# A change to a kernel

A Trainium2 kernel in raw Bass. Each change is traced through the code before it is run; then its result is given, and at the end why.

## The inputs

From the reference program:

~~~python
D_MODEL = 1024
BATCH = 1
SEQ = 512
DEPTH = 2
HEAD_DIM = 64
Q_BLOCK = 128
ROPE_THETA = 10000.0
NORM_EPS = 1e-6
A_HEADS = 8
A_KV_HEADS = 2
IDX_HEADS = 4
IDX_DIM = 64
DSA_TOPK = 256
B_HEADS = 8
B_KV_HEADS = 2
SWA_WINDOW = 128
C_HEADS = 8
C_KV_HEADS = 2
CMP_STRIDE = 16
CMP_LEN = 2 * CMP_STRIDE
CMP_HIDDEN = 128
SLC_BLOCK = 64
SLC_TOPN = 16
NSA_WINDOW = 512
D_HEADS = 8
Q_LORA = 256
KV_LORA = 128
NOPE_DIM = 64
ROPE_DIM = 32
V_DIM = 64
N_EVEN = (DEPTH + 1) // 2
N_ODD = DEPTH // 2
AB_SPLITS = (A_HEADS * HEAD_DIM, A_KV_HEADS * HEAD_DIM, A_KV_HEADS * HEAD_DIM, IDX_HEADS * IDX_DIM, IDX_DIM, IDX_HEADS, A_HEADS * HEAD_DIM, B_HEADS * HEAD_DIM, B_KV_HEADS * HEAD_DIM, B_KV_HEADS * HEAD_DIM, B_HEADS * HEAD_DIM)
AB_COLS = sum(AB_SPLITS)
AB_WIDTH = (A_HEADS + B_HEADS) * HEAD_DIM
CD_SPLITS = (C_HEADS * HEAD_DIM,) + (C_KV_HEADS * HEAD_DIM,) * 6 + (C_HEADS * 3, C_HEADS * HEAD_DIM, Q_LORA, KV_LORA, ROPE_DIM, D_HEADS * V_DIM)
DEPTH_2 = 4
N_MOD = 6
def setup_inputs(seed=0):
    out = dict(first_inputs(seed))
    for name, value in second_inputs(seed + 1).items():
        if name != "x":
            out[name + "_2"] = value
    return out
def setup_inputs(seed=0):
    import zlib
    import numpy as np
    out = dict(_drawn_inputs(seed))
    spreads = {}
    factors = {}
    for name, (base, spread) in spreads.items():
        noise = np.random.default_rng([zlib.crc32(name.encode()), seed]).standard_normal(out[name].shape)
        drawn = base * np.exp(spread * noise) if base else spread * noise
        out[name] = jnp.asarray(drawn.astype(out[name].dtype))
    for name, factor in factors.items():
        out[name] = (out[name] * factor).astype(out[name].dtype)
    return out
~~~

## The kernel

This version passes the check below. Parts that the changes do not touch are left out, as marked.

~~~python
from contextlib import ExitStack
import numpy as np
import concourse.bass as bass
from concourse import mybir
F32 = mybir.dt.float32
BF16 = mybir.dt.bfloat16
ALU = mybir.AluOpType
ACT = mybir.ActivationFunctionType
AX = mybir.AxisListType.X
P = 128
D = 1024
KD = D // P
S = 512
C = 256
ST = S // P
HD = 64
# ... lines 17 to 21 left out
BANK = 512
PROJ_BANKS = 6
TOPK = S // 4
CMP_STRIDE, CMP_LEN, CMP_HID = 16, 32, 128
CMP_HALF = CMP_LEN // 2
NCMP = S // CMP_STRIDE - 1
GRID = 64
ROWS = S // GRID
WIN = 16
TAPS = 31
# ... lines 32 to 34 left out
GW = 256
# ... lines 36 to 52 left out
    out, at = np.zeros((n, n), np.float32), 0
# ... lines 54 to 63 left out
    spread = np.zeros((P, tiles, P), np.float32)
# ... lines 65 to 93 left out
    pairs = np.zeros((P, P), np.float32)
# ... lines 95 to 102 left out
    sel = np.zeros((32, GRID, GRID), np.float32)
    for u in range(2 * WIN - 1):
        sel[u] = inside & (jk - cq + WIN - 1 == u)
    sel[31] = np.where(inside, 0.0, NEG)
# ... lines 107 to 109 left out
    scale = 1.0 / np.sqrt(np.float64(GW * S))
# ... lines 111 to 126 left out
IN_SHAPES = {
    "x": (KD, P, S), "ctx": (KD, P, C), "vectors": (P, NVEC), "sinks": (P, SINKS),
    "ab_in": (D, 2948), "ab_out": (D, D), "cd_in": (D, 2744), "cd_out": (D, D),
    "cmp_w1": (2, CMP_LEN * HD, CMP_HID), "cmp_w2": (2, CMP_HID, HD), "uq": (256, 768), "ukv": (128, 1024),
    "ada_w": (4, D, 6 * D), "mlp_w1": (4, D, FF), "mlp_w2": (4, FF, D), "at_qkv": (D, 1536), "at_o": (D, D),
# ... lines 132 to 138 stand in the diff
    ctx = ExitStack()
    with ctx:
        def sb(name, shape, dt=F32):
            return ctx.enter_context(nc.sbuf_tensor(name, shape, dt))
        def sem(name):
            return ctx.enter_context(nc.semaphore(name))
        ARENA = 24960
        X = sb("X", [P, KD, S])
        H = sb("H", [P, KD, S])
# ... lines 148 to 150 left out
        arena = sb("arena", [P, ARENA + 2 * BANK])
        partial = arena[:, ARENA:ARENA + 2 * BANK].rearrange("p (v n) -> p v n", v=2)
        ident = sb("ident", [P, P])
        identb = sb("identb", [P, P], BF16)
        half_select = sb("half_select", [P, 2, P], BF16)
        mean_d = sb("mean_d", [P, P])
# ... lines 157 to 165 left out
        sd = sb("sd", [P, S])
        rstd = sb("rstd", [P, S])
        eps = sb("eps", [P, 1])[:, :]
        q_diagonal = sd[:, :].rearrange("p (b n) -> p b n", b=Q_BUFS)
        psum = ctx.enter_context(nc.psum_tensor("psum", [P, 8 * BANK], F32))
        def bank(b, n=BANK, at=0):
            return psum[:, b * BANK + at:b * BANK + at + n]
# ... lines 173 to 176 left out
        def reserve(n, at=None):
            if at is not None:
                top[0] = at
            a = arena[:, top[0]:top[0] + n]
            top[0] += n
            assert top[0] <= ARENA, top[0]
            return a
        stage_of = {e: sem(f"{e}_stage") for e in ("pe", "act", "dve", "pool")}
        act_steps, dve_steps, pool_steps = sem("act_steps"), sem("dve_steps"), sem("pool_steps")
        inputs_in, tables_in = sem("inputs_in"), sem("tables_in")
        weights_in = [sem(f"weights_in{i}") for i in range(RING)]
        tile_ready, act_took, dve_took = sem("tile_ready"), sem("act_took"), sem("dve_took")
        ada_summed, ada_ready, ada_taken = sem("ada_summed"), sem("ada_ready"), sem("ada_taken")
        squares_ready, mean_ready, sd_ready = sem("squares_ready"), sem("mean_ready"), sem("sd_ready")
        square_read, scaled_ready, norm_ready = sem("square_read"), sem("scaled_ready"), sem("norm_ready")
        centred, sumsq_ready = sem("centred"), sem("sumsq_ready")
        spread_ready, yn_ready, swap_ready = sem("spread_ready"), sem("yn_ready"), sem("swap_ready")
        cos_ready, rope_done = sem("cos_ready"), sem("rope_done")
        scores_ready, negmax_ready, probs_ready = sem("scores_ready"), sem("negmax_ready"), sem("probs_ready")
        exp_done, turned = sem("exp_done"), sem("turned")
        copied = sem("copied")
        o_ready, o_taken = sem("o_ready"), sem("o_taken")
        pv_done = sem("pv_done")
        bias_in, bias_used = [sem("bias_in0"), sem("bias_in1")], sem("bias_used")
# ... lines 201 to 206 stand in the diff
        stages, blocks = [], []
        def block(view, upper=None):
            shape = view.shape
# ... lines 210 to 222 left out
        def next_ada():
            if not ada_left:
                return None
            layer, j = ada_left.pop(0)
            b = block(dram["ada_w"][layer, :, 512 * j:512 * j + 512].rearrange("(k p) n -> p k n", p=P))
            return b, layer, j
        def stage(kind, **kw):
            kw["kind"] = kind
            kw.setdefault("loads", [])
            stages.append(kw)
            return kw
        def wide(src, tiles_of, k=KD, cols=512, width=None, **kw):
            total = width or src.shape[1]
            groups_ = []
            for c0 in range(0, total, cols):
                c1 = min(total, c0 + cols)
                b = block(src[:, c0:c1].rearrange("(k p) n -> p k n", p=P))
                groups_.append([b, (c0, c1)])
                a = next_ada()
                groups_[-1].append(a)
            st = stage("project", groups=[], **kw)
            for b, (c0, c1), a in groups_:
                st["groups"].append((b, tiles_of(b, c0, c1), a))
            return st
        def t_tile(b, k, col, width, act, n, taker, op, dst, arg=None, part=0, tile=None):
# ... lines 248 to 250 left out
        def n_tile(b, k, col, width, act, tt, taker, op, dst, arg=None):
# ... lines 252 to 254 left out
        def norm(src, dst, n, gain, shift=None, sq=None):
# ... lines 256 to 261 left out
        WORK = 7680
        work = reserve(6144)
# ... lines 264 to 287 left out
        def headnorm(tiles, n, consts, rows, parts, swap=None, cos=None, sin=None, wk=None):
# ... lines 289 to 291 left out
        headnorm([(QA[:, t], V("qa_g")) for t in range(4)] + [(KA[:, 0], V("ka_g")), (KI[:, 0], V("ki_g"))]
                 + [(QB[:, t], V("qb_g")) for t in range(4)] + [(KB[:, 0], V("kb_g"))]
                 + [(QI[:, t], None) for t in range(2)],
                 S, pair_constants, PAIR_ROWS, P, swap_t, cos_t, sin_t, work)
        stage("dsa", wk=work)
        def causal(qt):
# ... lines 298 to 305 stand in the diff
                        units=2 * n // P, gate=gate, sink=sink, clamp=clamp, bias=bias, krows=krows, split=split)
        passes = []
        for t in range(4):
            passes.append(attn_pass(
# ... lines 310 to 323 left out
        work = reserve(6144)
# ... lines 325 to 331 left out
        GH = reserve(2 * ST * 12).rearrange("p (e t n) -> p e t n", e=2, t=ST)
# ... lines 333 to 380 left out
        passes = []
# ... lines 382 to 420 left out
        passes = []
# ... lines 422 to 426 left out
        attention(passes, work, 512)
        wide(dram["cd_out"], lambda b, c0, c1: residual_tiles(b, c0, c1, X, H, S, None))
        while ada_left:
            stage("project", groups=[(None, [], next_ada())])
        def mod(layer, chunk, v):
# ... lines 432 to 438 stand in the diff
            start_ada(layer + 1) if layer < 3 else None
            top[0] = 0
            hid = reserve(32 * S).rearrange("p (t s) -> p t s", s=S)
            hidc = reserve(32 * C).rearrange("p (t s) -> p t s", s=C) if with_ctx else None
            def up(b, c0, c1):
                out = []
                out += [t_tile(b, KD, P * j, P, H, S, "act", "relu2", hid[:, c0 // P + j]) for j in range(4)]
# ... lines 446 to 459 stand in the diff
        prep(0, True)
        norm(X, H, S, sg(0, 0), mod(0, 0, 0), sq=low_arena)
        norm(CX, CH, C, sg(0, 1), mod(0, 0, 1))
        top[0] = 0
        work = reserve(WORK)
        rope_t = reserve(2 * S + P)
        hn_t = reserve(PAIR_TILES * (PAIR_ROWS + P))
        Q = reserve(8 * S).rearrange("p (t s) -> p t s", s=S)
# ... lines 468 to 473 stand in the diff
                out += [t_tile(b, KD, P * j, P, H, S, "act", "copy", Q[:, c0 // P + j]) for j in range(4)]
                out += [t_tile(b, KD, P * j, P, CH, C, "act", "copy", QX[:, c0 // P + j]) for j in range(4)]
                return out
# ... lines 477 to 491 left out
        passes = []
# ... lines 493 to 498 left out
        for t in range(8):
            passes.append(attn_pass(
                lambda g, q0, q1, t=t: QX[:, t, q0:q1],
# ... lines 502 to 515 stand in the diff
        top[0] = 0
        work = reserve(7680)
# ... lines 518 to 526 stand in the diff
                if c0 < 1024:
                    out.append(t_tile(b, KD, P * j, P, H, S, "act", "scale", QN[:, c0 // P + j], 0.125))
                elif c0 < 2048:
                    kt = c0 // P - 8 + j
                    out.append(t_tile(b, KD, P * j, P, H, S, "act", "copy", KN[:, kt, 0:S]))
# ... lines 532 to 539 left out
        passes = []
# ... lines 541 to 550 left out
        norm(X, H, S, sg(0, 0), mod(2, 0, 0), sq=H)
# ... lines 552 to 556 left out
        work = reserve(4096)
# ... lines 558 to 563 left out
        stage("conv", U=U, CV=CV, sig=SIG, taps=work[:, 0:TAPS * P].rearrange("p (t n) -> p t n", t=TAPS))
        stage("layernorm", src=CV, dst=H, sq=SIG)
        wide(dram["pw2"], lambda b, c0, c1: [
# ... lines 567 to 584 stand in the diff
            for d2 in range(2):
                prs = []
                for tt in range(ST):
                    prs.append((FA[:, tt, g, d2 * P:d2 * P + P], dq[:, tt, 0:S]))
                    prs.append((FA[:, tt, g, GW + d2 * P:GW + d2 * P + P], dq[:, tt, S:2 * S]))
# ... lines 590 to 604 left out
        for s_, st in enumerate(stages):
# ... lines 606 to 613 left out
                for b, tiles, a in st["groups"]:
# ... lines 615 to 652 left out
            elif st["kind"] == "latnorm":
                n_squares += 3
        assert used == list(range(len(used))), used[:60]
        tables_before = []
# ... lines 657 to 663 stand in the diff
            st["sd0"], st["pe0"] = sd_count, misc_count
            sd_count += dict(norm=1, headnorm=2, latnorm=1, layernorm=1).get(st["kind"], 0)
            misc_count += dict(compress=7, rpb=16, layernorm=1).get(st["kind"], 0)
        def gate(eng, own, s):
# ... lines 668 to 672 left out
            if tables_before[s]:
                eng.wait_ge(tables_in, tables_before[s])
# ... lines 675 to 702 left out
        def attn_buffers(st):
            km = st["keys_max"]
            nb = 4 if km <= BANK else 2
            probs = [st["wk"][:, i * km:(i + 1) * km] for i in range(nb)]
            return probs, st["wk"][:, nb * km:nb * km + km // P * 4 * CHUNK].rearrange(
# ... lines 708 to 714 stand in the diff
                return None, HD * j, HD * j + HD
            return j % 2, P * (j // 2), P * (j // 2) + P
        def unit_keys(p, j):
# ... lines 718 to 721 left out
        def _(pe):
# ... lines 723 to 726 left out
            n = dict(block=0, ada=0, norm=0, sq=0, mean=0, spread=0, swap=0, unit=0, pair=0, pas=0, idx=0, down=0,
                     yn=0, rope=0, sumsq=0, misc=0, split=0)
            def weights(b):
                pe.wait_ge(weights_in[b % RING], landed[b])
            def modulation(a):
                layer, j = a[1], a[2]
                pe.wait_ge(ada_summed, n["ada"] + 1)
# ... lines 734 to 736 left out
                for v in range(vs):
                    for m in range(4):
                        last = nc.tensor.matmul(bank(7)[:, 2 * m + v:2 * m + v + 1], partial[:, v, P * m:P * m + P],
                                                ones[:, :], start=(v == 0 and m == 0), stop=(v == vs - 1 and m == 3),
                                                skip_group_check=True)
                last.then_inc(ada_ready, 1)
# ... lines 743 to 748 left out
            def project(st):
                waited = 0
                for b, tiles, a in st["groups"]:
                    if b is not None:
                        weights(b)
                    for t in tiles:
                        part, rows, cols = t.out
                        at = tiles_made[0] % PROJ_BANKS
                        if at in bank_freed:
# ... lines 758 to 765 stand in the diff
                                pe.wait_ge(norm_ready, st["norm_c"] + KD)
                            last = nc.tensor.matmul(out, lhs, rhs, start=(k == 0), stop=(k == len(t.pairs) - 1))
                        last.then_inc(tile_ready, 1)
                        tiles_made[0] += 1
                        taken[t.taker] += 1
                        bank_freed[at] = (act_took if t.taker == "act" else dve_took, taken[t.taker])
                    ride(a)
            def down(st):
                hid, hidc = st["hid"], st["hidc"]
                for half, kb, b, a in st["groups"]:
                    weights(b)
                    w = slot(b, KD)
                    for m in range(4):
# ... lines 779 to 782 left out
                        for k in range(KD):
                            if half == 0 and m == 0:
                                kt = KD * kb + k
                                pe.wait_ge(act_took, st["hid_done"][kt if hidc is None else 8 * (kt // 4) + 4 + kt % 4])
                            last = nc.tensor.matmul(bank(m), w[:, k, P * m:P * m + P], hid[:, KD * kb + k, :],
                                                    start=(kb == 0 and k == 0), stop=(kb == 3 and k == KD - 1))
                        if hidc is not None:
                            for k in range(KD):
                                last = nc.tensor.matmul(bank(4 + m // 2, C, C * (m % 2)), w[:, k, P * m:P * m + P],
                                                        hidc[:, KD * kb + k, :], start=(kb == 0 and k == 0 and m % 2 == 0),
                                                        stop=(kb == 3 and k == KD - 1), skip_group_check=True)
                        if kb == 3 or m == 3:
                            last.then_inc(tile_ready, 1)
                            tiles_made[0] += 1
                        if kb == 3:
                            taken["dve"] += 1
                            bank_freed[m] = bank_freed[4 + m // 2] = (dve_took, taken["dve"])
                    ride(a)
# ... lines 801 to 811 stand in the diff
                    pe.wait_ge(squares_ready, n["sq"] + k + 1)
                    last = nc.tensor.matmul(bank(6, st["n"]), mean_d[:, :], st["dst"][:, k, 0:st["n"]],
                                            start=(k == 0), stop=(k == KD - 1))
                last.then_inc(mean_ready, 1)
                n["sq"] += KD
            def headnorm(st):
                N, parts, rows = st["n"], st["parts"], st["rows"]
                normed = [t for t in st["tiles"] if t[1] is not None]
                sqb = st["wk"][:, 0:2 * S].rearrange("p (b s) -> p b s", b=2)
                for i in range(len(normed)):
                    pe.wait_ge(squares_ready, n["sq"] + i + 1)
                    last = nc.tensor.matmul(bank(0, N)[0:rows], st["consts"](i)[0], sqb[0:parts, i % 2, 0:N],
                                            start=(i == 0), stop=(i == len(normed) - 1))
                    last.then_inc(square_read, 1)
# ... lines 826 to 840 left out
                    n["rope"] += len(st["tiles"])
# ... lines 842 to 854 left out
                nc.tensor.matmul(bank(3 + i % 2, N)[0:parts], st["swap"], src, start=True,
                                 stop=True).then_inc(swap_ready, 1)
# ... lines 857 to 936 left out
                        nc.tensor.matmul(bank(n["idx"] % 2, nk), QI[lo:lo + 64, h // 2, qt * P:qt * P + P],
                                         KI[lo:lo + 64, 0, 0:nk], start=True, stop=True).then_inc(idx_ready, 1)
                        n["idx"] += 1
            def compress(st):
                wk = st["wk"]
                F = wk[:, 0:4 * CMP_HALF * NCMP].rearrange("p (v l n) -> p v l n", v=2, l=CMP_HALF)
# ... lines 943 to 955 left out
                for v in range(2):
# ... lines 957 to 960 left out
                    for g in range(2):
# ... lines 962 to 964 left out
                        else:
                            last = nc.tensor.matmul(psum[0:NCMP, 3 * BANK + 64 * g:3 * BANK + 64 * g + 64],
                                                    hid[:, v, g, :], w2, start=(g == 0), stop=True, skip_group_check=True)
                    last.then_inc(misc_pe, 1)
                for half in range(2):
                    for g in range(2):
                        last = nc.tensor.matmul(bank(6)[HD * g:HD * g + HD, half * 12 * ST:(half + 1) * 12 * ST],
                                                ident[:, HD * half:HD * half + HD], GC[:, :, 12 * g:12 * g + 12],
                                                start=(half == 0), stop=True, skip_group_check=True)
                last.then_inc(misc_pe, 1)
                n["misc"] += 7
            def latnorm(st):
                sqb = st["wk"][:, 0:3 * S].rearrange("p (b s) -> p b s", b=3)
                for i in range(3):
                    pe.wait_ge(squares_ready, n["sq"] + i + 1)
                    last = nc.tensor.matmul(bank(0 if i < 2 else 1), mean_d[:, :], sqb[:, i, :], start=(i != 1),
                                            stop=(i != 0))
                last.then_inc(mean_ready, 1)
                n["sq"] += 3
# ... lines 984 to 990 stand in the diff
                        n["misc"] += 1
            def conv(st):
                for c in range(CONV_PE):
# ... lines 994 to 999 left out
            def layernorm(st):
                for k in range(KD):
                    last = nc.tensor.matmul(bank(0), mean_d[:, :], st["src"][:, k, :], start=(k == 0), stop=(k == KD - 1))
                last.then_inc(misc_pe, 1)
                n["misc"] += 1
                for k in range(KD):
                    pe.wait_ge(squares_ready, n["sq"] + k + 1)
                    last = nc.tensor.matmul(bank(1), mean_d[:, :], st["sq"][:, k, :], start=(k == 0), stop=(k == KD - 1))
                last.then_inc(mean_ready, 1)
                n["sq"] += KD
            work_of = dict(project=project, down=down, norm=norm_sum, headnorm=headnorm, attention=attention, dsa=dsa,
                           compress=compress, latnorm=latnorm, rpb=rpb, conv=conv, layernorm=layernorm)
            for s, st in enumerate(stages):
                if s == 0 or not (st["kind"] in ("norm", "down", "prep", "conv") or st.get("chases")):
# ... lines 1014 to 1021 stand in the diff
                pe.sem_inc(stage_of["pe"], 1)
        @nc_block.scalar
        def _(act):
            steps = [0]
            n = dict(tile=0, sq=0, mean=0, unit=0, read=0, scaled=0, idx=0, misc_pe=0, misc_act=0, norm=0, pv=0, normed=0)
            def step(ins):
                ins.then_inc(act_steps, 1)
                steps[0] += 1
            def settle():
# ... lines 1031 to 1036 stand in the diff
                    for t in tiles:
                        n["tile"] += 1
                        if t.taker != "act":
                            continue
                        act.wait_ge(tile_ready, n["tile"])
                        part, rows, cols = t.out
                        at = (n["tile"] - 1) % PROJ_BANKS * BANK
# ... lines 1044 to 1046 left out
                        elif t.op == "scale":
                            nc.scalar.activation(t.dst, src, ACT.Copy, scale=t.arg).then_inc(act_took, 1)
# ... lines 1049 to 1052 left out
                        elif t.op == "plus":
                            nc.scalar.activation(t.dst, src, ACT.Identity, bias=t.arg).then_inc(act_took, 1)
                        elif t.op == "sigmoidb":
                            nc.scalar.activation(t.dst, src, ACT.Sigmoid, bias=t.arg).then_inc(act_took, 1)
# ... lines 1057 to 1061 left out
                for dst, src in st.get("extra", []):
                    step(nc.scalar.activation(dst, src, ACT.Copy))
                if n["read"]:
                    act.wait_ge(act_took, n["read"])
            def down(st):
                n["tile"] += 14
# ... lines 1068 to 1080 stand in the diff
                        act.wait_ge(scaled_ready, n["scaled"] + k + 1)
                        nc.scalar.activation(st["dst"][:, k, 0:N], st["dst"][:, k, 0:N], ACT.Identity,
                                             bias=st["shift"](k)).then_inc(norm_ready, 1)
                    act.wait_ge(norm_ready, n["normed"])
                    n["scaled"] += KD
            def headnorm(st):
                N, parts, rows = st["n"], st["parts"], st["rows"]
                normed = [t for t in st["tiles"] if t[1] is not None]
                sqb = st["wk"][:, 0:2 * S].rearrange("p (b s) -> p b s", b=2)
                for i, (data, g) in enumerate(normed):
                    if i >= 2:
                        act.wait_ge(square_read, n["sq"] + i - 1)
                    nc.scalar.activation(sqb[0:parts, i % 2, 0:N], data, ACT.Square).then_inc(squares_ready, 1)
                n["sq"] += len(normed)
                act.wait_ge(square_read, n["sq"])
                nc.scalar.activation(st["wk"][0:rows, 2 * S:2 * S + N], bank(0, N)[0:rows], ACT.Sqrt,
                                     bias=eps[0:rows]).then_inc(sd_ready, 1)
            def attention(st):
                units = units_of(st)
                probs, turned_b = attn_buffers(st)
                d = depths(st)
                base, pv0 = n["unit"], n["pv"]
                def copy_turned(u):
                    pi, j = units[u]
                    p = st["passes"][pi]
                    a, b, nk = unit_keys(p, j)
                    rows, chunk = min(P, p["krows"]), u // 4
                    act.wait_ge(turned, base + u + 1)
                    if chunk >= 2:
                        act.wait_ge(pv_done, pv0 + chunk - 1)
                    t0 = (4 + (u % d["nt"])) * BANK
                    g, q0, q1 = unit_rows(p, j)
                    q0, q1 = q0 % CHUNK, (q1 - 1) % CHUNK + 1
                    if p["split"]:
                        src = psum[0:rows, t0:t0 + (b - a) * P].rearrange("p (t g s) -> p t g s", g=2, s=HD)
                        dst = turned_b[0:rows, chunk % 2, a:b, :, q0:q1]
                    else:
                        src = psum[0:rows, t0:t0 + (b - a) * P].rearrange("p (t s) -> p t s", s=P)
                        dst = turned_b[0:rows, chunk % 2, a:b, g, q0:q1]
                    nc.scalar.activation(dst, src, ACT.Copy).then_inc(copied, 1)
                U, lag = len(units), d["turn"]
                for u in range(U + lag):
                    if u < U:
                        pi, j = units[u]
                        p = st["passes"][pi]
                        a, b, nk = unit_keys(p, j)
                        act.wait_ge(negmax_ready, base + u + 1)
                        if u >= d["nb"]:
                            act.wait_ge(turned, base + u - d["nb"] + 1)
                        c = (base + u) % 8
                        if p["sink"] is not None:
                            step(nc.scalar.activation(small[:, 32 + c:33 + c], p["sink"], ACT.Exp, bias=small[:, c:c + 1]))
                        s0 = (u % d["nb"]) * d["wide"]
                        nc.scalar.activation(probs[u % d["nb"]][:, 0:nk], psum[:, s0:s0 + nk], ACT.Exp,
                                             bias=small[:, c:c + 1], accum_out=small[:, 8 + c:9 + c]).then_inc(exp_done, 1)
                    if u >= lag:
                        copy_turned(u - lag)
                n["unit"] += U
                n["pv"] += U // 4
                act.wait_ge(copied, n["unit"])
# ... lines 1141 to 1151 left out
            def compress(st):
# ... lines 1153 to 1158 left out
                nc.scalar.activation(KCT[:, 0:NCMP], bank(2, NCMP), ACT.Copy).then_inc(misc_act, 1)
                act.wait_ge(misc_pe, 6)
                nc.scalar.activation(VCN[0:NCMP, :], bank(3, P)[0:NCMP], ACT.Copy).then_inc(misc_act, 1)
# ... lines 1162 to 1165 left out
            def latnorm(st):
# ... lines 1167 to 1171 left out
                act.wait_ge(mean_ready, n["norm"])
                step(nc.scalar.activation(st["wk"][:, 3 * S:4 * S], bank(0), ACT.Sqrt, bias=eps, scale=float(D // 256)))
                nc.scalar.activation(st["wk"][:, 4 * S:5 * S], bank(1), ACT.Sqrt, bias=eps,
                                     scale=float(D // 128)).then_inc(sd_ready, 1)
            def rpb(st):
# ... lines 1177 to 1192 stand in the diff
                    for tap in range(TAPS):
                        if c >= 1:
                            act.wait_ge(taps_used, (c - 1) * TAPS + tap + 1)
                        nc.scalar.activation(st["taps"][:, tap, :], ident[:, :], ACT.Copy,
                                             scale=V("cv_w")[:, k * TAPS + tap:k * TAPS + tap + 1]).then_inc(taps_ready, 1)
# ... lines 1198 to 1201 left out
            def layernorm(st):
                for k in range(KD):
                    act.wait_ge(centred, k + 1)
                    nc.scalar.activation(st["sq"][:, k, :], st["src"][:, k, :], ACT.Square).then_inc(squares_ready, 1)
                n["norm"] += 1
                act.wait_ge(mean_ready, n["norm"])
                nc.scalar.activation(sd[:, :], bank(1), ACT.Sqrt, bias=eps).then_inc(sd_ready, 1)
                for k in range(KD):
                    act.wait_ge(scaled_ready, n["scaled"] + k + 1)
                    nc.scalar.activation(st["dst"][:, k, :], st["dst"][:, k, :], ACT.Silu, bias=V("cv_lnb")[:, k:k + 1],
                                         scale=V("cv_lng")[:, k:k + 1]).then_inc(norm_ready, 1)
                n["scaled"] += KD
                n["normed"] += KD
                act.wait_ge(norm_ready, n["normed"])
# ... lines 1216 to 1225 left out
            step(nc.scalar.activation(diagm[:, :], arena[:, 0:P], ACT.Copy))
            step(nc.scalar.activation(prevm[:, :], arena[:, P:2 * P], ACT.Copy))
            settle()
            act.sem_inc(inputs_in, 32)
# ... lines 1230 to 1238 stand in the diff
                if f:
                    f(st)
                settle()
                act.sem_inc(stage_of["act"], 1)
# ... lines 1243 to 1249 stand in the diff
            def settle():
                dve.wait_ge(dve_steps, steps[0])
            def chain(ins):
                step(ins)
                settle()
            pending = []
            def ride(a):
                if pending:
                    layer, j = pending.pop()[1:]
                    vs = ada_vectors(layer, j)
                    dve.wait_ge(ada_ready, n["ada"] + 1)
                    bias = V(f"ada_b{layer}")[:, 4 * j:4 * j + 4].unsqueeze(2).to_broadcast([P, 4, vs])
# ... lines 1262 to 1265 left out
                if a:
                    b, layer, j = a
# ... lines 1268 to 1271 left out
                    for k in range(KD):
                        for v in range(vs):
# ... lines 1274 to 1276 left out
                            else:
                                dve.wait_ge(dve_steps, steps[0] - vs + 1)
                                ins = nc.vector.scalar_tensor_tensor(partial[:, v, :], w[:, k, :], cond[:, k, v:v + 1],
# ... lines 1280 to 1290 left out
                for b, tiles, a in st["groups"]:
# ... lines 1292 to 1318 left out
            def down(st):
                for half, kb, b, a in st["groups"]:
                    if kb < 3:
                        n["tile"] += 1
                    else:
                        for m in range(4):
# ... lines 1325 to 1328 left out
                            ins = nc.vector.scalar_tensor_tensor(X[:, o, :], bank(m), st["gate"](o), X[:, o, :], ALU.mult,
                                                                 ALU.add)
                            if st["hidc"] is not None and m % 2:
                                for c in (m - 1, m):
                                    step(ins)
                                    ins = nc.vector.scalar_tensor_tensor(
# ... lines 1335 to 1338 left out
                dve.wait_ge(dve_took, n["took"])
                if n["ada"]:
                    dve.wait_ge(ada_taken, n["ada"])
# ... lines 1342 to 1351 stand in the diff
                    dve.wait_ge(norm_ready, st["norm0"] + KD)
                else:
                    n["scaled"] += KD
                    dve.wait_ge(scaled_ready, n["scaled"])
            def headnorm(st):
                N, parts, rows, wk = st["n"], st["parts"], st["rows"], st["wk"]
# ... lines 1358 to 1360 left out
                dve.wait_ge(sd_ready, n["sd"] + 1)
                nc.vector.reciprocal(wk[0:rows, 3 * S:3 * S + N], wk[0:rows, 2 * S:2 * S + N]).then_inc(sd_ready, 1)
                n["sd"] += 2
                T = len(st["tiles"])
                rope = st["swap"] is not None
                def scale(i):
# ... lines 1367 to 1369 left out
                    dve.wait_ge(spread_ready, n["spread"] + 1)
# ... lines 1371 to 1414 left out
                        chain(nc.vector.tensor_tensor(psum[:, s0:s0 + S], psum[:, s0:s0 + S], p["bias"](j), ALU.add))
# ... lines 1416 to 1442 left out
                        nc.vector.tensor_scalar(pb, pb, by, p["gate"](j), ALU.mult, ALU.mult).then_inc(probs_ready, 1)
# ... lines 1444 to 1453 left out
                        nc.vector.tensor_tensor(p["dst"][:, 0:N], src, p["z"][:, 0:N], ALU.mult).then_inc(o_taken, 1)
                    else:
                        nc.vector.tensor_copy(p["dst"][:, 0:N], src).then_inc(o_taken, 1)
# ... lines 1457 to 1472 left out
            def dsa(st):
# ... lines 1474 to 1476 left out
                for qt in range(1, ST):
                    nk = (qt + 1) * P
                    for h in range(4):
# ... lines 1480 to 1484 left out
                        else:
                            ins = nc.vector.scalar_tensor_tensor(acc[h % 2][:, 0:nk], wk[:, i * S:i * S + nk], w,
# ... lines 1487 to 1496 left out
            def compress(st):
                wk = st["wk"]
                F = wk[:, 0:4 * CMP_HALF * NCMP].rearrange("p (v l g n) -> p v l g n", v=2, l=CMP_HALF, g=2)
                step(nc.vector.tensor_copy(cmpmb[:, :, 0:NCMP], cmpm[:, :, :]))
                for v, (own, pe_) in enumerate(((KC, "pe_k"), (VC, "pe_v"))):
                    dve.wait_ge(misc_pe, v + 1)
                    for g in range(2):
                        for half in range(2):
# ... lines 1505 to 1510 left out
                            ins = nc.vector.tensor_tensor(F[lo:lo + HD, v, :, g, :], win, add, ALU.add)
# ... lines 1512 to 1556 left out
                    nc.vector.tensor_tensor(st["dst"][:, k, :], st["src"][:, k, :], rstd[:, :],
                                            ALU.mult).then_inc(scaled_ready, 1)
# ... lines 1559 to 1599 left out
                        ins = nc.gpsimd.tensor_tensor(st["sq"][:, 0, 0:N], st["sq"][:, 0, 0:N], st["sq"][:, k, 0:N],
                                                      ALU.add)
# ... lines 1602 to 1628 left out
                        nc.gpsimd.tensor_tensor(t1b[:, i % 2, 0:N], src, st["cos"][0:parts, 0:N],
                                                ALU.mult).then_inc(cos_ready, 1)
                        n["swap"] += 1
                    if st["swap"] is not None:
                        n["rope"] += len(st["tiles"])
# ... lines 1634 to 1689 left out
    rpb = np.ones((32, 16 * 15), np.float32)
# ... lines 1691 to 1727 left out
    dram = {n: nc.dram_tensor(f"in_{n}", a.shape, mybir.dt.from_np(a.dtype), kind="ExternalInput").ap()
            for n, a in arrays.items()}
# ... lines 1730 to 1733 left out
~~~

## The check

Each version is built for the chip and then run in the instruction-level simulator with its race detector on. The run must end, and the outputs must be finite and agree with the reference within bounds. A version can fail by a data race, a semaphore race, a deadlock, NaN or inf, wrong values, a read of memory that it has not written, or a refusal by the build. The simulator fills memory that was never written with NaN and refuses most reads of bytes that still belong to an earlier tile.

## Change 1, to the kernel above

~~~diff
--- before.py
+++ after.py
@@ -132,7 +132,8 @@
     "na_qkv": (D, 3 * D), "na_rpb": (32, 16 * 15), "na_o": (D, D), "pw1": (D, 2 * D), "pw2": (D, D), "ft_w": (D, D),
 }
 class Tile:
-    def __init__(self, pairs, out, taker, op, dst, arg=None, tile=None):
+    def __init__(self, pairs, out, taker, op, dst, arg=None, tile=None, first=0):
+        self.first = first
         self.tile = tile
         self.pairs, self.out, self.taker, self.op, self.dst, self.arg = pairs, out, taker, op, dst, arg
 def build_program(nc, dram, out_dram, stages_kept=10000):
@@ -201,6 +202,7 @@
         idx_ready, relu_ready, idx_taken = sem("idx_ready"), sem("relu_ready"), sem("idx_taken")
         scratch_in, out_done = sem("scratch_in"), sem("out_done")
         q_ready = sem("q_ready")
+        rstd_diagonal, rstd_ready = sem("rstd_diagonal"), sem("rstd_ready")
         glu_done, taps_ready, taps_used = sem("glu_done"), sem("taps_ready"), sem("taps_used")
         misc_pe, misc_act, misc_dve = sem("misc_pe"), sem("misc_act"), sem("misc_dve")
         rpb_table = nc.dram_tensor("rpb_table", (16, GRID, 15, GRID), F32).ap()
@@ -298,8 +300,8 @@
             return 0, qt + 1
         def causal_pv():
             return [(kt, kt * P, S) for kt in range(ST)]
-        def attention(passes, wk, keys_max):
-            stage("attention", passes=passes, wk=wk, keys_max=keys_max)
+        def attention(passes, wk, keys_max, loads=()):
+            stage("attention", passes=passes, wk=wk, keys_max=keys_max, loads=list(loads))
         def attn_pass(q, k, v, keys, pv, dst=None, z=None, masks=None, first=True, last=True, n=S, gate=None, sink=None,
                       clamp=False, bias=None, krows=P, split=True):
             return dict(q=q, k=k, v=v, keys=keys, pv=pv, dst=dst, z=z, masks=masks, first=first, last=last, n=n,
@@ -432,7 +434,7 @@
             return lambda k: mods[:, layer % 2, chunk * KD + k, v:v + 1]
         def sg(half, v):
             return lambda k: sgain[:, half, v, k:k + 1]
-        def mlp(layer, with_ctx):
+        def mlp(layer, with_ctx, loads=(), after_tables=False):
             norm(X, H, S, sg(1, 0), mod(layer, 3, 0), sq=low_arena)
             if with_ctx:
                 norm(CX, CH, C, sg(1, 1), mod(layer, 3, 1))
@@ -446,14 +448,15 @@
                 if with_ctx:
                     out += [t_tile(b, KD, P * j, P, CH, C, "act", "relu2", hidc[:, c0 // P + j]) for j in range(4)]
                 return out
-            wide(dram["mlp_w1"][layer], up)
+            wide(dram["mlp_w1"][layer], up, after_tables=after_tables)
             groups = []
             for half in range(2):
                 for kb in range(4):
                     b = block(dram["mlp_w2"][layer, 1024 * kb:1024 * kb + 1024, 512 * half:512 * half + 512]
                               .rearrange("(k p) n -> p k n", p=P))
                     groups.append((half, kb, b, next_ada()))
-            stage("down", groups=groups, hid=hid, hidc=hidc, gate=mod(layer, 5, 0), gatec=mod(layer, 5, 1))
+            stage("down", groups=groups, hid=hid, hidc=hidc, gate=mod(layer, 5, 0), gatec=mod(layer, 5, 1),
+                  loads=list(loads))
         def prep(layer, with_ctx):
             stage("prep", layer=layer, needs=[(0, 0), (1, 0)] + ([(0, 1)] if with_ctx else [])
                   + ([(1, 1)] if layer == 0 else []))
@@ -468,6 +471,7 @@
         QX = reserve(8 * C).rearrange("p (t s) -> p t s", s=C)
         K2 = reserve(2 * (S + C)).rearrange("p (t s) -> p t s", s=S + C)
         V2 = reserve(6 * 256).rearrange("p (t n) -> p t n", t=6)
+        na_sel, na_rpb = reserve(GRID * GRID), reserve(16 * 15)
         def at_tiles(b, c0, c1):
             out = []
             if c0 < 1024:
@@ -502,14 +506,16 @@
                 lambda g, k0, k1, t=t: K2[:, t // 4, S + k0:S + k1],
                 lambda g, kt, t=t: V2[:, 4 + kt, HD * (2 * (t // 4) + g):HD * (2 * (t // 4) + g) + HD],
                 lambda qt: (0, 2), [(kt, 0, C) for kt in range(2)], CH[:, t], n=C))
-        attention(passes, work, 768)
+        attention(passes, work, 768, [(na_sel[0:32], dram["na_select"]), (na_rpb[0:32], dram["na_rpb"])])
+        stage("rpb", sel=na_sel, rpb=na_rpb,
+              tab=arena[:, KD * S:KD * S + 2 * GRID * GRID].rearrange("p (m n) -> p m n", m=2))
         def at_out(b, c0, c1):
             out = []
             out += residual_tiles(b, c0, c1, X, H, S, mod(0, 2, 0))
             out += residual_tiles(b, c0, c1, CX, CH, C, mod(0, 2, 1))
             return out
         wide(dram["at_o"], at_out)
-        mlp(0, True)
+        mlp(0, True, after_tables=True)
         prep(1, True)
         norm(X, H, S, sg(0, 0), mod(1, 0, 0), sq=H)
         norm(CX, CH, C, sg(0, 1), mod(1, 0, 1))
@@ -518,9 +524,6 @@
         QN = reserve(8 * S).rearrange("p (t s) -> p t s", s=S)
         KN = reserve(8 * (S + C)).rearrange("p (t s) -> p t s", s=S + C)
         VN = reserve(6 * 1024).rearrange("p (t n) -> p t n", t=6)
-        na_sel, na_rpb = KN.rearrange("p t s -> p (t s)")[:, 0:4096], VN.rearrange("p t s -> p (t s)")[:, 0:240]
-        na_tab = QN.rearrange("p t s -> p (t s)")
-        stage("rpb", sel=na_sel, rpb=na_rpb, tab=na_tab, load_first=True)
         def na_tiles(b, c0, c1):
             out = []
             for j in range(4):
@@ -567,18 +570,17 @@
             t_tile(b, KD, P * j, P, H, S, "dve", "residb", X[:, c0 // P + j],
                    (V("cv_b2")[:, c0 // P + j:c0 // P + j + 1], mod(2, 2, 0)(c0 // P + j), SIG[:, j % 2]), tile=c0 // P + j)
             for j in range(4)])
-        mlp(2, False)
+        dg = reserve(2 * 512, at=32 * S).rearrange("p (k n) -> p k n", k=2)
+        dq = reserve(ST * 2 * S).rearrange("p (k n) -> p k n", k=ST)
+        mlp(2, False, loads=[(dg, dram["dft_group"].rearrange("(k p) n -> p k n", p=P)),
+                             (dq, dram["dft_seq"].rearrange("(k p) n -> p k n", p=P))])
         prep(3, False)
         norm(X, H, S, sg(0, 0), mod(3, 0, 0), sq=H)
         top[0] = 0
         FA = reserve(ST * 4 * 512).rearrange("p (t g n) -> p t g n", t=ST, g=4)
-        dg = reserve(2 * 512).rearrange("p (k n) -> p k n", k=2)
-        dq = reserve(ST * 2 * S).rearrange("p (k n) -> p k n", k=ST)
         tmpf = reserve(2 * S).rearrange("p (t s) -> p t s", s=S)
-        stage("idle", loads=[(dg, dram["dft_group"].rearrange("(k p) n -> p k n", p=P)),
-                             (dq, dram["dft_seq"].rearrange("(k p) n -> p k n", p=P))])
         tl = [Tile([(H[:, 2 * g + k, tt * P:tt * P + P], dg[:, k, :]) for k in range(2)], (0, P, 512), "act", "copy",
-                   FA[:, tt, g, :]) for g in range(4) for tt in range(ST)]
+                   FA[:, tt, g, :], first=2 * g) for g in range(4) for tt in range(ST)]
         stage("project", groups=[(None, tl, None)])
         tl = []
         for g in range(4):
@@ -657,7 +659,7 @@
         n_tab = 0
         for st in stages:
             tables_before.append(n_tab)
-            n_tab += 16 * (2 if st["kind"] == "rpb" else len(st["loads"]))
+            n_tab += 16 * len(st["loads"])
         N_INPUTS = 11
         sd_count = misc_count = 0
         for st in stages:
@@ -708,7 +710,7 @@
                 "p (c t g s) -> p c t g s", c=2, g=2, s=CHUNK)
         def depths(st):
             if st["keys_max"] <= BANK:
-                return dict(nb=4, wide=BANK, nt=2, scale=2, turn=3)
+                return dict(nb=4, wide=BANK, nt=2, scale=1, turn=3)
             return dict(nb=2, wide=2 * BANK, nt=1, scale=1, turn=2)
         def unit_rows(p, j):
             if p["split"]:
@@ -758,8 +760,8 @@
                             pe.wait_ge(*bank_freed[at])
                         out = psum[part:part + rows, at * BANK:at * BANK + cols]
                         for k, (lhs, rhs) in enumerate(t.pairs):
-                            if st["chases"] and waited < k + 1:
-                                waited = k + 1
+                            if st["chases"] and waited < t.first + k + 1:
+                                waited = t.first + k + 1
                                 pe.wait_ge(norm_ready, st["norm_x"] + waited)
                             if st["chases"] and cols == C and waited <= KD and st["norm_c"] is not None:
                                 waited = KD + 1
@@ -801,11 +803,16 @@
             def norm_sum(st):
                 if st["sd0"]:
                     pe.wait_ge(sd_ready, st["sd0"])
+                    pe.wait_ge(norm_ready, st["norm0"])
                 if st["sq"] is not None:
                     pe.wait_ge(sumsq_ready, n["sumsq"] + 1)
-                    nc.tensor.matmul(bank(6, st["n"]), mean_d[:, :], st["sq"][:, 0, 0:st["n"]], start=True,
-                                     stop=True).then_inc(mean_ready, 1)
+                    for i in range(ST):
+                        last = nc.tensor.matmul(bank(6)[:, i:i + 1], st["sq"][:, 0, P * i:P * i + P], mean_d[:, 0:1],
+                                                start=(i == 0), stop=(i == ST - 1), skip_group_check=True)
+                    last.then_inc(mean_ready, 1)
                     n["sumsq"] += 1
+                    pe.wait_ge(rstd_diagonal, n["sumsq"])
+                    nc.tensor.matmul(bank(6), mean_d[:, :], rstd[:, :], start=True, stop=True).then_inc(rstd_ready, 1)
                     n["sq"] += KD
                     return
                 for k in range(KD):
@@ -984,7 +991,7 @@
             def rpb(st):
                 for m in range(2):
                     for c in range(8):
-                        if n["idx"] >= 0 and m * 8 + c >= 2:
+                        if m * 8 + c >= 2:
                             pe.wait_ge(misc_act, 4 + m * 8 + c - 1)
                         nc.tensor.matmul(bank(c % 2)[0:120], st["rpb"][0:32, 120 * m:120 * m + 120],
                                          st["sel"][0:32, 512 * c:512 * c + 512], start=True, stop=True).then_inc(misc_pe, 1)
@@ -1014,8 +1021,6 @@
                     gate(pe, "pe", s)
                 elif tables_before[s] > tables_before[s - 1]:
                     pe.wait_ge(tables_in, tables_before[s])
-                if st["kind"] == "rpb":
-                    pe.wait_ge(tables_in, tables_before[s] + 32)
                 f = work_of.get(st["kind"])
                 if f:
                     f(st)
@@ -1031,6 +1036,8 @@
                 if steps[0]:
                     act.wait_ge(act_steps, steps[0])
             def project(st):
+                if st.get("after_tables"):
+                    act.wait_ge(scratch_in, 16 * 16)
                 if st.get("pads") is not None:
                     pads = st["pads"]
                 for b, tiles, a in st["groups"]:
@@ -1068,13 +1075,16 @@
             def norm(st):
                 N = st["n"]
                 into = st["dst"] if st["sq"] is None else st["sq"]
+                if st["sq"] is not None:
+                    step(nc.scalar.activation(sd[:, 8:9], eps, ACT.Sqrt))
                 for k in range(KD):
                     if st["sq"] is not None:
                         act.wait_ge(dve_took, st["x_done"][k])
                     nc.scalar.activation(into[:, k, 0:N], st["src"][:, k, 0:N], ACT.Square).then_inc(squares_ready, 1)
                 n["norm"] += 1
                 act.wait_ge(mean_ready, n["norm"])
-                nc.scalar.activation(sd[:, 0:N], bank(6, N), ACT.Sqrt, bias=eps).then_inc(sd_ready, 1)
+                cols = N if st["sq"] is None else ST
+                nc.scalar.activation(sd[:, 0:cols], bank(6, cols), ACT.Sqrt, bias=eps).then_inc(sd_ready, 1)
                 n["normed"] += KD
                 if st["shift"] is not None:
                     for k in range(KD):
@@ -1177,16 +1187,13 @@
                 for m in range(2):
                     for c in range(8):
                         act.wait_ge(misc_pe, st["pe0"] + m * 8 + c + 1)
-                        if m == 1 and c == 0:
-                            act.wait_ge(scratch_in, 128)
-                        nc.scalar.activation(st["tab"][0:120, 512 * c:512 * c + 512], bank(c % 2)[0:120],
+                        nc.scalar.activation(st["tab"][0:120, m, 512 * c:512 * c + 512], bank(c % 2)[0:120],
                                              ACT.Copy).then_inc(misc_act, 1)
                     act.wait_ge(misc_act, 4 + 8 * (m + 1))
                     for h in range(8):
                         act.dma_start(rpb_table[8 * m + h].rearrange("c r j -> r c j"),
-                                      st["tab"][15 * h:15 * h + 15, :].rearrange("p (c j) -> p c j", c=GRID)
+                                      st["tab"][15 * h:15 * h + 15, m, :].rearrange("p (c j) -> p c j", c=GRID)
                                       ).then_inc(scratch_in, 16)
-                act.wait_ge(scratch_in, 256)
             def conv(st):
                 for c in range(CONV_PE):
                     k = KD - CONV_PE + c
@@ -1230,9 +1237,6 @@
             for s, st in enumerate(stages):
                 if s == 0 or not (st["kind"] in ("prep", "conv") or (st["kind"] == "norm" and st["sq"] is not None)):
                     gate(act, "act", s)
-                if st["kind"] == "rpb":
-                    act.dma_start(st["sel"][0:32, :], dram["na_select"]).then_inc(tables_in, 16)
-                    act.dma_start(st["rpb"][0:32, :], dram["na_rpb"]).then_inc(tables_in, 16)
                 for dst, src in st["loads"]:
                     act.dma_start(dst, src).then_inc(tables_in, 16)
                 f = work_of.get(st["kind"])
@@ -1243,7 +1247,7 @@
         @nc_block.vector
         def _(dve):
             steps = [0]
-            n = dict(tile=0, took=0, ada=0, unit=0, pair=0, spread=0, swap=0, cos=0, sd=0, idx=0, scaled=0, rope=0, yn=0, pv=0)
+            n = dict(tile=0, took=0, ada=0, unit=0, pair=0, spread=0, swap=0, cos=0, sd=0, idx=0, scaled=0, rope=0, yn=0, pv=0, diag=0)
             def step(ins):
                 ins.then_inc(dve_steps, 1)
                 steps[0] += 1
@@ -1342,10 +1346,21 @@
             def norm(st):
                 N = st["n"]
                 dve.wait_ge(sd_ready, n["sd"] + 1)
-                chain(nc.vector.reciprocal(rstd[:, 0:N], sd[:, 0:N]))
+                if st["sq"] is None:
+                    chain(nc.vector.reciprocal(rstd[:, 0:N], sd[:, 0:N]))
+                    by = rstd[:, 0:N]
+                else:
+                    chain(nc.vector.reciprocal(sd[:, ST:2 * ST], sd[:, 0:ST]))
+                    nc.vector.scalar_tensor_tensor(
+                        rstd[:, :].rearrange("p (t q) -> p t q", t=ST), ident[:, :].unsqueeze(1).to_broadcast([P, ST, P]),
+                        float(D), sd[:, ST:2 * ST].unsqueeze(2).to_broadcast([P, ST, P]), ALU.mult,
+                        ALU.mult).then_inc(rstd_diagonal, 1)
+                    n["diag"] += 1
+                    dve.wait_ge(rstd_ready, n["diag"])
+                    by = bank(6)
                 for k in range(KD):
                     nc.vector.scalar_tensor_tensor(st["dst"][:, k, 0:N], st["src"][:, k, 0:N], st["gain"](k),
-                                                   rstd[:, 0:N], ALU.mult, ALU.mult
+                                                   by, ALU.mult, ALU.mult
                                                    ).then_inc(norm_ready if st["shift"] is None else scaled_ready, 1)
                 n["sd"] += 1
                 if st["shift"] is None:
~~~

### Trace

1. The diff, hunk by hunk:
   - `Tile` gains `first=0`.
   - New semaphores `rstd_diagonal` and `rstd_ready`.
   - `attention` and `mlp` accept `loads`, and `mlp` passes `after_tables` to its first `wide`.
   - `na_sel` (4096 words) and `na_rpb` (240) are reserved in the layer 0 layout and loaded during that attention. `rpb` follows it, with `tab` at arena 4096..12288.
   - The layer 1 `rpb` stage goes.
   - `dg` and `dq` are reserved at 16384 and loaded during `mlp(2)`'s `down`. The idle stage goes, and the DFT tiles get `first=2 * g`.
   - `n_tab` becomes `16 * len(st["loads"])`.
   - `scale` goes from 2 to 1 for narrow attention.
   - The chase wait adds `t.first`.
   - `norm_sum`, ACT `norm` and DVE `norm` take a new path: four column sums in bank 6, square root, diagonal in `rstd`, spread by PE into bank 6.
   - `rpb` waits and loads are trimmed.

2. Arithmetic of the new norm. For i=0..3, `bank(6)[:, i:i+1]` receives `sq[:, 0, 128i:128i+128].T @ mean_d[:, 0:1]`, shape [128,1]: the mean square of token 128i+q lands on partition q. Only i=0 has `start`. The Trainium skill's PSUM page says that `first_mm` clears the written-bits of the whole bank over the written quadrants. Columns 1, 2 and 3 therefore find clear bits and overwrite, and column 0 is not written again. ACT takes the root of 4 columns; DVE inverts into `sd[:, 4:8]`. The diagonal is `ident * 1024 * inv`, and `mean_d` (1/1024) sums it: out[m, 128t+q] = inv[q,t] on every partition. `latnorm`'s `scale=float(D // 256)` agrees with 1/D. Every printed `norm` with `sq` has n=S, so ST=4 fits. The values hold.

3. Order inside that norm. Column sums increment `mean_ready`; ACT waits on it and increments `sd_ready`; DVE waits `n["sd"] + 1`. `chain` settles the reciprocal before the diagonal reads `sd[:, 4:8]`. The diagonal write carries `rstd_diagonal`, and PE waits `n["sumsq"]` after its increment: 1 on the first norm, 2 on the next. PE then overwrites bank 6, whose ACT read is behind `sd_ready`. DVE waits `rstd_ready >= n["diag"]`. Both counters move once per `sq` norm only, so no other increment can satisfy these waits.

4. Can PE overwrite bank 6 while DVE still multiplies from it? The next PE writer may be the context norm, which is not gated. The added `pe.wait_ge(norm_ready, st["norm0"])` holds it until the earlier norm's eight outputs. With a shift, ACT gives those after `scaled_ready`; without one, DVE does. The projection that runs meanwhile uses banks 0 to 5 and `modulation` bank 7. DVE's last reads precede `norm_ready`, so this closes. The counting of `norm0` is left out, but DVE's printed `st["norm0"] + KD` fixes it as the count before the stage.

5. Deadlock through that wait? Finishing the earlier norm needs only its own sums and spread from PE, issued before PE reaches this wait. ACT's gated context norm needs PE's previous stage increment, also already issued. No cycle.

6. `rstd` and `sd` reuse. A new diagonal overwrites `rstd` after DVE itself waited for the previous spread. A context norm's readers of `rstd` end with `scaled_ready` or `norm_ready` waits. ACT's early write of `sd[:, 8:9]` is ungated: could `sd` as `q_diagonal` still be read? Between attention and each later `sq` norm stands a projection that ACT gates on. After a norm or layernorm, ACT waits `norm_ready`, which follows DVE's read of `sd`. Columns 0:4, 4:8 and 8:9 are disjoint inside one norm, and the write of column 8 is stepped and settled at the stage end.

7. Operands. DVE's multiply has one SBUF tensor, a `[P,1]` gain and one PSUM tensor; the skill's PSUM page permits one PSUM tensor input. The diagonal has two SBUF inputs at partition 0, same quadrant. The one-column moving operand matches `ones[:, :]` in `modulation`.

8. `rpb` in its new place. Layout: 7680 + 1152 + hn + 4096 + 2048 + 1536 + 1536 + 4096 + 240 = 22384 + hn words, limit 24960, leaving 2576 for `PAIR_TILES * (PAIR_ROWS + P)`. The constants are left out; the first headnorm has 11 normed tiles. Eleven tiles with 22 rows would take 1650; 16 with 32 rows would take 2560. It fits for such sizes, but the margin cannot be summed exactly.

9. The loads are issued by ACT at the attention stage, into words no other buffer of this layout holds. `n_tab` rises by 32 for the next stage, so `gate` at `rpb` waits for both through `tables_before[s]`. The removed `+ 32` waits thus have replacements.

10. `tab` at 4096..12288 covers the tail of `work`, rope constants, `hn_t` and part of `Q`, all finished once the gated `rpb` starts. Each m has its own half, so the removed `scratch_in` wait of 128 is not needed. PE at trip m*8+c=2 waits `misc_act` 5: compress left 4, so trip 0's copy has left bank 0. At trip 15 it waits 18, covering trip 13. Before the DMAs ACT waits 12, then 20. `misc_pe` order stays compress, rpb, layernorm.

11. DMA reads of `tab` stay in flight through `at_o`. Who overwrites it? The `mlp` norm squares go to `low_arena`; its defining line is left out, though `tab` starting at KD*S matches an 8*512-word low part. `hid` covers 0..16384 and is written by ACT `relu2`, which now starts with `act.wait_ge(scratch_in, 16 * 16)`: all 16 DMAs at 16 each. That also precedes, through stage semaphores, any layer 1 bias read of `rpb_table`.

12. With `rpb` gone from layer 1, that projection follows norms and may chase them. Q tiles raise `waited` to 8. The K groups' context tiles have cols 256, wait `norm_c + KD` and set `waited` to 9, before any V group at c0 >= 2048. So wide V tiles from `CH` are covered. Banks reused after `down` are held by `bank_freed`.

13. `dg` 16384..17408 and `dq` 17408..21504 lie above `hid`; `with_ctx` is False, so `hidc` is absent. `FA` and `tmpf` occupy 0..9216. ACT's `down` is gated before it issues the loads. At `prep(3)`, which PE does not gate, the `elif tables_before[s] > tables_before[s - 1]` wait runs, so PE has both tables before the DFT. Chase: g=0 waits 1, 2; g=1 waits 3, 4; g=3 waits 7, 8, matching `H[:, 2 * g + k]`. ACT's writes to `FA` follow `tile_ready`, and PE matmuls finish in program order behind `down`.

14. `scale=1`: ACT's exp at u waits `negmax_ready` and the turn of u-4, while turns lag by 3. The DVE loop is partly left out. A scale one unit behind needs exp(u-1), which needs negmax(u-1), already issued. The wide branch uses the same lag with fewer buffers, so no circular wait shows.

15. Weighing: no fault is met. The riskiest access is DVE's read of bank 6 against the next norm's PE write, closed by `pe.wait_ge(norm_ready, st["norm0"])`. The residual doubts are the arena sum and the unseen `low_arena` and chase bookkeeping. The forecast is a pass.

Verdict before the run: it passes the check (chance of passing: 82 in 100).

### Result

The version passed the check.

## Why change 1 passed

A near version failed with a data race:

~~~text
RaceCondition: Single-core race (core 0)
READ(H) without proper synchronization with prior op WRITE(H) which is Activation instruction #1557, but this READ is only synchronized with Activation instructions through #1556.
Prior Instruction I-14640 : ACT Activation wait:S[scaled_ready]>=83 out=[dt.float32@H_set+1024:[[4096, 128], [1, 512]]] in=[dt.float32@H_set+1024:[[4096, 128], [1, 512]], dt.float32@mods_set+100:[[192, 128], [1, 1]], 1, 0] func=ActivationFunctionType.Identity  update:S[norm_ready]++1
[cut]
~~~

From that version to this one:

~~~diff
--- before.py
+++ after.py
@@ -133,5 +133,6 @@
 }
 class Tile:
-    def __init__(self, pairs, out, taker, op, dst, arg=None, tile=None):
+    def __init__(self, pairs, out, taker, op, dst, arg=None, tile=None, first=0):
+        self.first = first
         self.tile = tile
         self.pairs, self.out, self.taker, self.op, self.dst, self.arg = pairs, out, taker, op, dst, arg
@@ -580,5 +581,5 @@
         tmpf = reserve(2 * S).rearrange("p (t s) -> p t s", s=S)
         tl = [Tile([(H[:, 2 * g + k, tt * P:tt * P + P], dg[:, k, :]) for k in range(2)], (0, P, 512), "act", "copy",
-                   FA[:, tt, g, :]) for g in range(4) for tt in range(ST)]
+                   FA[:, tt, g, :], first=2 * g) for g in range(4) for tt in range(ST)]
         stage("project", groups=[(None, tl, None)])
         tl = []
@@ -760,6 +761,6 @@
                         out = psum[part:part + rows, at * BANK:at * BANK + cols]
                         for k, (lhs, rhs) in enumerate(t.pairs):
-                            if st["chases"] and waited < k + 1:
-                                waited = k + 1
+                            if st["chases"] and waited < t.first + k + 1:
+                                waited = t.first + k + 1
                                 pe.wait_ge(norm_ready, st["norm_x"] + waited)
                             if st["chases"] and cols == C and waited <= KD and st["norm_c"] is not None:
~~~

The easiest place to break is the DFT projection. With the idle stage gone it can chase the last norm, so PE may read `H` while ACT is still finishing it. The `chases` assignment is left out, so that link is inferred.

The near version tested `waited < k + 1`. Each DFT tile has two pairs, k=0 and 1, so `waited` stopped at 2, while tiles with g=1 read `H[:, 2 * g + k]`, that is slices 2 and 3. No later chase wait covered them.

The message fits: the prior write is at `H_set+1024`, which is slice 2 at 512 elements each, by the shift activation that increments `norm_ready`. The read was synchronized only through #1556, one activation short of #1557. The cut message does not print the reading instruction; likely it is the g=1 matmul.

Now `first=2 * g` and `t.first + k + 1` give waits 1, 2 for g=0, 3, 4 for g=1, 5, 6 for g=2 and 7, 8 for g=3, each reached before its slice is read. Before change 1 the idle stage stood between norm and projection, likely leaving it gated. The deciding rule comes from the code and the message: a wait must cover the slice read, not the loop's position.

On a chip. No chip run of this version is shown, and a pass in the simulator leaves that open.

The trace in hindsight. The forecast was right. Step 13 decided it: "g=1 waits 3, 4; g=3 waits 7, 8, matching `H[:, 2 * g + k]`" is the line the near version lacked. Step 15 ranked the bank 6 read as riskiest instead; it is guarded by `pe.wait_ge(norm_ready, st["norm0"])`.

One sentence of step 6 is too broad: "After a norm or layernorm, ACT waits `norm_ready`" does not hold for a norm without a shift, because ACT's `act.wait_ge(norm_ready, n["normed"])` stands under `if st["shift"] is not None:`. The run shows no fault from it.

Step 8 rested on unprinted constants, step 11 on `low_arena`, step 12 on context tiles and `chases`, step 14 on the DVE loop; step 4 inferred `norm0`. The pass settles, for the simulator, that the arena fits and that `scale=1` does not deadlock.

To carry over. When a removed stage lets a consumer chase its producer slice by slice, compare each wait's count with the slice index actually read, not with the inner loop counter, for tiles that start past slice 0.
